# A change to a kernel

A Trainium2 kernel in raw Bass. Each change is traced through the code before it is run; then its result is given, and at the end why.

## The inputs

From the reference program:

~~~python
D_MODEL = 2048
BATCH = 1
SEQ = 256
DEPTH = 1
GRID_W = 64
CTX_LEN = 256
MIX_WIDTH = D_MODEL
DA_HEADS = 8
DA_QK_DIM = 64
DA_V_DIM = 2 * DA_QK_DIM
DA_WIDTH = DA_HEADS * DA_V_DIM
NA_HEADS = 8
NA_HEAD_DIM = 128
NA_WIDTH = NA_HEADS * NA_HEAD_DIM
NA_WIN_ROWS = 8
NA_WIN_COLS = 16
Q_BLOCK = 128
ROPE_BASE = 10000.0
NORM_EPS = 1e-6
SUBLN_EPS = 1e-5
IN_COLS = 4 * DA_WIDTH + 4 * NA_WIDTH
NA_OFF = 4 * DA_WIDTH
CHUNK = 64
D_MIX = D_MODEL
D_CONV = D_MIX // 2
D_MLSTM = D_MIX - D_CONV
CONV_K = 3
M_HEADS = 8
M_HEAD_DIM = D_MLSTM // M_HEADS
D_IN = 3 * D_CONV + 4 * D_MLSTM + 2 * M_HEADS
PEER_HEADS = 8
N_KEYS = 128
N_EXPERTS = N_KEYS * N_KEYS
PEER_TOPK = 16
PEER_QDIM = 256
PEER_HALF = PEER_QDIM // 2
PEER_BLOCK = 128
ALPHA = (2 * DEPTH) ** 0.25
BETA = (8 * DEPTH) ** -0.25
LN_EPS = 1e-5
_drawn_inputs = setup_inputs
def setup_inputs(seed=0):
    out = dict(first_inputs(seed))
    for name, value in second_inputs(seed + 1).items():
        if name != "x":
            out[name + "_2"] = value
    return out
def setup_inputs(seed=0):
    import zlib
    import numpy as np
    out = dict(_drawn_inputs(seed))
    spreads = {}
    factors = {'norm_g': 8.0,
     'b_mod': 3.572,
     'lam_q1': 8.0,
     'lam_k1': 8.0,
     'lam_q2': 3.851,
     'lam_k2': 8.0,
     'subln_g': 8.0,
     'rpb': 8.0,
     'ln_in_b_2': 4.67,
     'conv_b_2': 8.0,
     'mh_norm_g_2': 5.159,
     'ln1_b_2': 5.065,
     'ln2_b_2': 5.616}
    for name, (base, spread) in spreads.items():
        noise = np.random.default_rng([zlib.crc32(name.encode()), seed]).standard_normal(out[name].shape)
        drawn = base * np.exp(spread * noise) if base else spread * noise
        out[name] = __import__('jax').numpy.asarray(drawn.astype(out[name].dtype))
    for name, factor in factors.items():
        out[name] = (out[name] * factor).astype(out[name].dtype)
    return out
~~~

## The kernel

This version passes the check below. Parts that the changes do not touch are left out, as marked.

~~~python
import concourse.bass as bass
from concourse import mybir
from contextlib import ExitStack, contextmanager
T = 256
D = 2048
P = 128
KT = D // P
TT = T // P
WA = 1024
HEADS = 8
SLAB = 1024
LAMBDA_INIT = 0.2
MASKED = -1e30
# ... lines 14 to 20 stand in the diff
C_KEEP, C_ALL = 512, 1224
H_OFFSET = 212960
@contextmanager
def loop(eng, count, step=1):
    with eng.Fori(0, count // step) as i:
        yield i * step if step > 1 else i
def peer_block_kernel(nc, io):
    F, R = mybir.dt.float32, mybir.dt.float32r
# ... lines 29 to 32 left out
    ds = bass.ds
    ctx = ExitStack()
    def lasting_sem(name):
        return ctx.enter_context(nc.semaphore(name))
    used, to_clear = [], []
    def sem(name):
        used.append(nc.alloc_semaphore(name=name))
        return used[-1]
# ... lines 41 to 51 left out
    with ctx:
        def keep(name, shape, dt=F):
            return ctx.enter_context(nc.sbuf_tensor(name, shape, dt))
        raw = keep("raw", [P, NRAW, SLAB])
        w_hi = [keep(f"w_hi{i}", [P, SLAB], R) for i in range(2)]
        w_lo = [keep(f"w_lo{i}", [P, SLAB], R) for i in range(2)]
        raw_ready = [lasting_sem(f"raw_ready{i}") for i in range(NRAW)]
        hi_ready = lasting_sem("hi_ready")
        lo_ready = lasting_sem("lo_ready")
        multiplied = lasting_sem("multiplied")
        HALVES = [slice(0, SLAB // 2), slice(SLAB // 2, SLAB)]
        def halves(reg, m):
            return 2 * m if reg is None else reg * 2 + 2 * m
        def past(reg, n, scale=1):
            return n if reg is None else (reg if scale == 1 else reg * scale) + n
        def pairs(eng, before, body, items=2 * HEADS):
# ... lines 68 to 74 left out
        def wait_multiplied(eng, reg, n):
            eng.wait_ge(multiplied, halves(reg, n) + 4)
        passed = lasting_sem("passed")
        def raw_wait(eng, slab):
            reg, off = slab
            if reg is None:
                eng.wait_ge(raw_ready[off % NRAW], 16 * (off // NRAW + 1))
            else:
                eng.wait_ge(raw_ready[off % NRAW], reg * 4 + 16 * (off // NRAW + 1))
        def load_slabs(sp, src, base, first, last):
            def one(reg, off):
                n = base + off if reg is None else reg + (base + off)
                src_at = off if reg is None else reg + off
                if base + off >= NRAW:
                    sp.wait_ge(lo_ready, n * 2 - 2 * (NRAW - 1))
                sp.dma_start(raw[:, off % NRAW, :], src(src_at)).then_inc(raw_ready[off % NRAW], 16)
            if last - first <= NRAW:
                for off in range(first, last):
                    one(None, off)
                return
            with loop(sp, last - first, NRAW) as i:
                for s in range(NRAW):
                    one(i, first + s)
        def round_slab(act, reg, m):
            raw_wait(act, (reg, m))
            for x, half in enumerate(HALVES):
                act.wait_ge(multiplied, halves(reg, m) + (x + 1))
                act.activation(w_hi[m % 2][:, half], raw[:, m % NRAW, half], ACT.Copy).then_inc(hi_ready, 1)
        def split_slab(dve, reg, m):
            for x, half in enumerate(HALVES):
                dve.wait_ge(hi_ready, halves(reg, m) + (x + 1))
                dve.tensor_tensor(w_lo[m % 2][:, half], raw[:, m % NRAW, half], w_hi[m % 2][:, half].bitcast(F),
                                  ALU.subtract).then_inc(lo_ready, 1)
        def carry(eng):
            eng.sem_inc(passed, 1)
        def mm3(pe, out, lhs, rhs, start, stop):
            pe.matmul(out, lhs[0], rhs[0], start=start, stop=False)
            pe.matmul(out, lhs[0], rhs[1], start=False, stop=False)
            return pe.matmul(out, lhs[1], rhs[0], start=False, stop=stop)
# ... lines 114 to 133 left out
        PS = ctx.enter_context(nc.psum_tensor("PS", [P, 8, 512], F))
        cst = keep("cst", [P, C_KEEP])
        ident = cst[:, C_IDENT:C_IDENT + P]
        h_dram = nc.dram_tensor("h_dram", (P, TT, D), F, kind="Internal").ap()
        x_tok = io["x"].rearrange("(t p) d -> p t d", p=P)
        g_dram = nc.dram_tensor("g_dram", (N_KEYS * N_KEYS * T, 1), F, kind="Internal").ap()
        g_blank = g_dram.rearrange("(i n c) o -> i n (c o)", n=8, c=N_KEYS * T // 8)
        g_by_row = g_dram.rearrange("(i j t) o -> i j (t o)", j=N_KEYS, t=T)
        g_blanked = lasting_sem("g_blanked")
# ... lines 143 to 149 left out
        def chain(eng, name):
            if name not in chains:
                chains[name] = [sem(name), 0]
            def step(instruction):
                chains[name][1] += 1
                instruction.then_inc(chains[name][0], 1)
# ... lines 156 to 161 stand in the diff
        src_in2 = lambda n: io["w_in2_s"][n]
        src_out2 = lambda n: io["w_out2_s"][n]
        src_wq = lambda n: io["wq_s"][n]
        src_u = lambda n: io["u_s"][n]
        v_view = io["v"].rearrange("(i j) (a c) -> (j a) i c", j=N_KEYS, a=2)
# ... lines 167 to 173 stand in the diff
        def transpose_in(pe, src, sem_src, copied, done, banks=(0, 1)):
# ... lines 175 to 193 left out
        h_buf = nc.alloc_sbuf_tensor_at("h_buf", [P, TT, D], F, offset=H_OFFSET)
# ... lines 195 to 207 left out
        with ExitStack() as first:
            def buf(name, shape, dt=F, where=first):
                return where.enter_context(nc.sbuf_tensor(name, shape, dt))
            csta = buf("csta", [P, C_ALL - C_KEEP])
            perm = csta[:, C_PERM - C_KEEP:C_PERM - C_KEEP + P]
# ... lines 213 to 219 stand in the diff
            late = first.enter_context(ExitStack())
            x_hi = buf("x_hi", [P, KT, 2 * T], R, late)
            x_lo = buf("x_lo", [P, KT, 2 * T], R, late)
            with ExitStack() as ph:
                xs = buf("xs", [P, 4, D], F, ph)
                xT = buf("xT", [P, KT, 2 * T], F, ph)
# ... lines 226 to 249 stand in the diff
                        sp.dma_start(cin[:, :, :], io["c_cols"]).then_inc(c_in, 16)
                        load_slabs(sp, src_mod, 0, 0, NRAW)
                        load_slabs(sp, src_mod, 0, NRAW, N_MOD)
                        load_slabs(sp, src_a, base["a"], 0, NRAW)
                    @blk.gpsimd
                    def _(pool):
# ... lines 256 to 260 left out
                        with loop(pool, KT) as k:
                            pool.wait_ge(x_round, k + 1)
                            pool.tensor_tensor(x_lo[:, k, :], xT[:, k, :], x_hi[:, k, :].bitcast(F), ALU.subtract)
                    @blk.scalar
                    def _(act):
                        for t in range(4):
                            act.dma_start(xs[:, t, :], io["x" if t < 2 else "ctx"][(t % 2) * P:(t % 2 + 1) * P, :])\
# ... lines 268 to 291 stand in the diff
                        for k in range(0, KT, 2):
                            act.wait_ge(tr, k + 1)
# ... lines 294 to 338 stand in the diff
                               .then_inc(rms_asked, 1)
                        for t in range(4):
                            dve.wait_ge(rms_given, t + 1)
# ... lines 342 to 349 stand in the diff
                        step(dve.tensor_tensor(lamp[:, :, :], lamv[:, 0:4:2, :], lamv[:, 1:4:2, :], ALU.mult))
                        dve.tensor_reduce(lam[:, 0:2], lamp[:, :, :], X, ALU.add).then_inc(lam_asked, 1)
# ... lines 352 to 413 stand in the diff
                            for t in range(4):
                                if k == 0:
# ... lines 416 to 424 stand in the diff
                src = src_a if n == "a" else src_b
                acc_free, copied, permuted, perm_free = (sem(f"{x}_{n}") for x in ("acc_free", "copied", "permuted", "perm_free"))
                staged = buf(f"staged_{n}", [P, 2, T], F, ph)
                roped = buf(f"roped_{n}", [P, 2, 2, T], F, ph)
                with stage() as blk:
# ... lines 430 to 438 left out
                    def _(act):
                        act.sem_inc(acc_free, 2)
                        for part, dst, width in ((0, q_sb, T), (1, k_sb, 2 * T)):
                            m1 = m0 + 16 * part
                            with loop(act, HEADS, 2) as j:
                                for u in range(2):
# ... lines 445 to 447 left out
                                    if not rope:
                                        act.activation(dst[:, j + u, :], PS[:, u, 0:width], ACT.Copy).then_inc(acc_free, 1)
                                        continue
                                    act.wait_ge(perm_free, j + (8 * part + u + 1))
                                    if part:
                                        act.activation(dst[:, j + u, T:2 * T], PS[:, u, T:2 * T], ACT.Copy)
                                    act.activation(staged[:, u, :], PS[:, u, 0:T], ACT.Copy).then_inc(acc_free, 1)
                        for part, dst, nt in ((2, v_sb, 4), (3, g_sb, 2)):
# ... lines 456 to 462 stand in the diff
                                                       ACT.Copy if part == 2 else ACT.Silu)
                                i.then_inc(copied, 1)
                    @blk.vector
                    def _(dve):
                        if rope:
                            dve.sem_inc(perm_free, 2)
                        step = chain(dve, f"dve_{n}")
                        rotated = sem(f"rotated_{n}")
                        for part, dst in ((0, q_sb), (1, k_sb)):
                            m1 = m0 + 16 * part
                            with loop(dve, HEADS, 2) as j:
                                for s in range(4):
                                    split_slab(dve, j * 2, m1 + s + 1)
                                for u in range(2 if rope else 0):
                                    dve.wait_ge(permuted, j + (8 * part + u + 1))
                                    dve.tensor_tensor(roped[:, u, 0, :], staged[:, u, :], cos_t, ALU.mult)
                                    dve.tensor_tensor(roped[:, u, 1, :], PS[:, 2 + u, 0:T], sin_t, ALU.mult).then_inc(rotated, 1)
# ... lines 480 to 486 stand in the diff
                        for part, cols in ((0, slice(0, T)), (1, slice(0, 2 * T))):
                            m1 = m0 + 16 * part
                            with loop(pe, HEADS, 2) as j:
                                for u in range(2):
                                    pe.wait_ge(acc_free, j + (8 * part + u + 1))
# ... lines 492 to 497 left out
                        for part, nt in ((2, 4), (3, 2)):
                            for c in range(2):
                                m1 = m0 + 16 * part + 8 * c
# ... lines 501 to 509 left out
            def attend_a(q_sb, k_sb, v_sb, g_sb, ph):
# ... lines 511 to 513 left out
                at_ = buf("at_a", [P, 2, 512], F, ph)
                atT = buf("atT_a", [P, 2, 512], F, ph)
                sm = buf("sm_a", [P, 2, 12], F, ph)
                junk = buf("junk_a", [P, P], F, ph)
                ss = buf("ss", [P, 3, HEADS, TT], F, ph)
                sub_g = buf("sub_g", [P, P], F, ph)
                names = ("head_in", "scores", "mx", "nm", "exps", "recips", "recl", "p1s", "attn", "attnT", "attnT_sb",
                         "pv", "o_out", "o_squared", "sub_g_in", "weighted", "mean", "root", "root_r")
# ... lines 522 to 539 stand in the diff
                        stage_head(None, 0)
# ... lines 541 to 549 left out
                    def _(pe):
                        def score(reg, e):
# ... lines 552 to 556 left out
                            for i in range(2):
                                r = slice(64 * i, 64 * i + 64)
                                last = pe.matmul(PS[:, 2 * t + i, :], qs[r, w, t * P:(t + 1) * P], ks[r, w, :],
                                                 start=True, stop=True)
# ... lines 561 to 576 stand in the diff
                                head = e // 2 * P
                                feats = slice(head, head + P) if reg is None else ds(reg * P + head, P)
# ... lines 579 to 584 stand in the diff
                        def maxima(reg, e):
# ... lines 586 to 609 left out
                            weigh(None, 0)
# ... lines 611 to 616 stand in the diff
                        dve.wait_ge(weighted, 1)
# ... lines 618 to 626 left out
                    def _(act):
                        act.preload_act_table(ACT.Exp)
                        def exponentials(reg, e):
                            t = e % 2
                            act.wait_ge(nm, past(reg, e + 1, 2))
                            for i in range(2):
                                act.activation(pr[t][:, i, :], PS[:, 2 * t + i, :], ACT.Exp, bias=sm[:, t, 2 + i:3 + i],
                                               scale=0.125, accum_out=sm[:, t, 4 + i:5 + i]).then_inc(exps, 1)
# ... lines 635 to 641 stand in the diff
                            act.wait_ge(o_squared, past(reg, e + 1, 2))
                            act.activation(junk[:, :], PS[:, 6 + t, 0:P], ACT.Square,
                                           accum_out=ss[:, 0, past(reg, e // 2), t:t + 1]).then_inc(o_squared, 1)
                            act.activation(o_a[:, t, feats], PS[:, 6 + t, 0:P], ACT.Copy).then_inc(o_out, 1)
                            if reg is not None or e + 2 < 2 * HEADS:
                                exponentials(reg, e + 2)
                        def start():
                            exponentials(None, 0)
# ... lines 650 to 655 stand in the diff
                qs = buf("qs_b", [P, 2, T], F, ph)
                sc = buf("sc_b", [P, 2, 512], F, ph)
                at_ = buf("at_b", [P, 2, 512], F, ph)
                atT = buf("atT_b", [P, 2, 512], F, ph)
                sm = buf("sm_b", [P, 2, 4], F, ph)
                names = ("head_in", "scores", "biased", "mx", "exps", "recips", "attnT", "attnT_sb", "pv", "o_out")
                head_in, scores, biased, mx, exps, recips, attnT, attnT_sb, pv, o_out = (
                    sem("b_" + x) for x in names)
                scale = float(P) ** -0.5
                with stage() as blk:
# ... lines 666 to 709 left out
                        def add_bias(reg, e):
                            t = e % 2
                            dve.wait_ge(scores, past(reg, e + 1, 2))
                            dve.scalar_tensor_tensor(sc[:, t, 0:T], PS[:, t, 0:T], scale, bias[:, t, past(reg, e // 2), :],
                                                     ALU.mult, ALU.add)
                            dve.tensor_scalar(sc[:, t, T:2 * T], PS[:, t, T:2 * T], scale, None, ALU.mult).then_inc(biased, 1)
                            dve.wait_ge(biased, past(reg, e + 1, 2))
                            dve.tensor_reduce(sm[:, t, 0:1], sc[:, t, :], X, ALU.max, negate=True).then_inc(mx, 1)
# ... lines 718 to 731 left out
                    def _(act):
# ... lines 733 to 738 left out
                        def item(reg, e):
# ... lines 740 to 745 left out
                            feats = slice(head, head + P) if reg is None else ds(reg * P + head, P)
# ... lines 747 to 754 left out
            for n in ("a", "b"):
                with ExitStack() as ph:
                    q_sb = buf(f"q_{n}", [P, HEADS, T], F, ph)
                    k_sb = buf(f"k_{n}", [P, HEADS, 2 * T], F, ph)
                    v_sb = buf(f"v_{n}", [P, 4, WA], F, ph)
                    g_sb = buf(f"g_{n}", [P, TT, WA], F, ph)
# ... lines 761 to 767 stand in the diff
                                for r2 in range(2):
                                    r = 2 * t + r2
                                    pool.dma_start(bias[64 * r2:64 * r2 + 64, t, :, :],
# ... lines 771 to 782 stand in the diff
                        if n == "a":
                            attend_a(q_sb, k_sb, v_sb, g_sb, ph2)
# ... lines 785 to 787 left out
            with ExitStack() as ph:
# ... lines 789 to 792 left out
                diag = buf("diag", [P, 2, P], F, ph)
                tmp = buf("tmp1", [P, TT, 512], F, ph)
                junk = buf("junk1", [P, D], F, ph)
                tr, rnd, cp, diag_made, gate_mm, gate_out, xin, gated, resid, squared, asked, given, prod = (
# ... lines 797 to 799 left out
                with stage() as blk:
                    @blk.sync
                    def _(sp):
                        load_slabs(sp, src_out, base["out"], NRAW, N_OUT)
                        load_slabs(sp, src_in2, base["in2"], 0, NRAW)
# ... lines 805 to 811 stand in the diff
                    @blk.tensor
                    def _(pe):
                        both = [o_a, o_b]
                        for b in range(KT // 2):
                            if b >= 2:
                                pe.wait_ge(cp, b - 1)
                            for k in range(2):
                                for t in range(TT):
                                    kk = 2 * b + k
# ... lines 821 to 861 left out
                    def _(dve):
                        step = chain(dve, "dve_out1")
                        for b in range(KT // 2):
                            dve.wait_ge(rnd, b + 1)
# ... lines 866 to 876 stand in the diff
# ... lines 877 to 909 left out
        def buf2(name, shape, dt=F, where=second):
            return where.enter_context(nc.sbuf_tensor(name, shape, dt))
# ... lines 912 to 1329 left out
        def buf3(name, shape, dt=F, where=top):
            return where.enter_context(nc.sbuf_tensor(name, shape, dt))
        GB = 2
# ... lines 1333 to 1354 left out
        with ExitStack() as ph:
# ... lines 1356 to 1391 left out
            with stage() as blk:
                @blk.sync
                def _(sp):
# ... lines 1395 to 1400 left out
                    for t in range(TT):
                        sp.wait_ge(ready, t + 1)
                        sp.dma_start(io["out"][t * P:(t + 1) * P, :], hb[:, t, :]).then_inc(out_done, 16)
                    sp.wait_ge(out_done, 32)
# ... lines 1405 to 1411 stand in the diff
                            for t in range(TT):
                                pool.indirect_dma_start(g_dram, bass.IndirectOffsetOnAxis(spot[:, t, h, k:k + 1], 0),
                                                        gt[:, t, h, k:k + 1], None, compute_op=ALU.add).then_inc(scattered, 16)
# ... lines 1415 to 1598 left out
                def _(dve):
# ... lines 1600 to 1730 left out
                    wait_multiplied(dve, None, v0 + N_V)
                    for t in range(TT):
                        for c in range(4):
                            hh = hb[:, t, c * 512:(c + 1) * 512]
                            i = dve.scalar_tensor_tensor(hh, hh, ALPHA, PS[:, 4 * t + c, :], ALU.mult, ALU.add)
                        step(i)
                        norm_stats(dve, step, hb, t, asked)
# ... lines 1738 to 1744 stand in the diff
    import numpy as np
# ... lines 1746 to 1765 left out
def feature_slabs(w):
    import numpy as np
    n = w.shape[1] // P
    return np.ascontiguousarray(w.reshape(2, 8, P, n, P).transpose(3, 0, 2, 1, 4)).reshape(2 * n, P, SLAB)
def token_slabs(w):
    import numpy as np
    n = w.shape[1] // 512
    return np.ascontiguousarray(w.reshape(8, 2, P, n, 512).transpose(3, 0, 2, 1, 4)).reshape(8 * n, P, SLAB)
def cols(v):
    return v.reshape(-1, P).T
def lay_out(i):
    import numpy as np
    w_in, w2 = i["w_in"][0], i["w_in_2"][0]
# ... lines 1779 to 1784 stand in the diff
        "c_cols": np.stack([cols(i["c"][0]), cols(i["c_ctx"])], axis=2),
# ... lines 1786 to 1792 stand in the diff
        "final_g": i["final_g"][None], "ln_in_g": i["ln_in_g_2"][None], "ln_in_b": i["ln_in_b_2"][None],
        "w_in2_s": np.concatenate([conv, feature_slabs(w2[:, 3 * WA:5 * WA]), token_slabs(w2[:, 5 * WA:7 * WA])]),
# ... lines 1795 to 1809 left out
    arrays, io = {}, {}
# ... lines 1811 to 1813 left out
        io[name] = nc.dram_tensor(f"in_{name}", a.shape, mybir.dt.from_np(a.dtype), kind="ExternalInput").ap()
# ... lines 1815 to 1818 left out
~~~

## The check

Each version is built for the chip and then run in the instruction-level simulator with its race detector on. The run must end, and the outputs must be finite and agree with the reference within bounds. A version can fail by a data race, a semaphore race, a deadlock, NaN or inf, wrong values, a read of memory that it has not written, or a refusal by the build. The simulator fills memory that was never written with NaN and refuses most reads of bytes that still belong to an earlier tile. The race detector takes semaphore waits and drains, with what follows from them, as order. Queue order serves between TensorE's matmuls and transposes, except in the row-tile case below; on another engine it does not order a compute instruction's write after an earlier compute instruction's read, whatever the distance. It also counts as data races, when nothing orders them, two engines on one PSUM bank and 32-partition quadrant, reads included; two matmuls from different row tiles of one tiling mode into one bank and quadrant; and two Pool instructions in which different Q7 cores both read or both write the same 16 partitions, the cores being counted from each operand's start partition. A wait on an engine's compute instruction covers its earlier compute instructions. Most reads of SBUF or PSUM bytes last written under another tensor's name are refused, padding included.

## Change 1, to the kernel above

~~~diff
--- before.py
+++ after.py
@@ -14,7 +14,7 @@
 ALPHA = 2 ** 0.25
 N_KEYS = 128
 TOPK = 16
-N_MOD, N_WIN_A, N_WIN_B, N_OUT, N_WIN2, N_OUT2, N_WQ, N_U, N_V = 96, 64, 64, 32, 112, 32, 32, 256, 256
+N_MOD, N_WIN_A, N_GATE, N_WIN_B, N_OUT, N_WIN2, N_OUT2, N_WQ, N_U, N_V = 64, 64, 32, 64, 32, 112, 32, 32, 256, 256
 NRAW = 4
 C_IDENT, C_ONES, C_TRI, C_IOTA = 0, 128, 256, 384
 C_PERM, C_COS, C_SIN, C_NAMASK, C_EYE8 = 512, 640, 896, 1152, 1216
@@ -156,6 +156,7 @@
                 eng.wait_ge(chains[name][0], chains[name][1])
             return step
         src_mod = lambda n: io["w_mod_s"][n]
+        src_gate = lambda n: io["w_gate_s"][n]
         src_a = lambda n: io["w_in_a"][n]
         src_b = lambda n: io["w_in_b"][n]
         src_out = lambda n: io["w_out_s"][n]
@@ -167,7 +168,7 @@
         src_v = lambda n: v_view[n]
         base = {}
         at = 0
-        for name, n in (("mod", N_MOD), ("a", N_WIN_A), ("b", N_WIN_B), ("out", N_OUT), ("in2", N_WIN2),
+        for name, n in (("mod", N_MOD), ("a", N_WIN_A), ("gate", N_GATE), ("b", N_WIN_B), ("out", N_OUT), ("in2", N_WIN2),
                         ("out2", N_OUT2), ("wq", N_WQ), ("u", N_U), ("v", N_V)):
             base[name] = at
             at += n
@@ -213,7 +214,9 @@
             cos_t = csta[:, C_COS - C_KEEP:C_COS - C_KEEP + T]
             sin_t = csta[:, C_SIN - C_KEEP:C_SIN - C_KEEP + T]
             na_mask = csta[:, C_NAMASK - C_KEEP:C_NAMASK - C_KEEP + 64]
-            modT = buf("modT", [P, 96])
+            gateT = buf("gateT", [P, KT, 2])
+            csilu = buf("csilu", [P, KT, 2])
+            bm = buf("bm", [P, 48 + KT])
             lam = buf("lam", [P, 8])
             o_a = buf("o_a", [P, TT, WA])
             o_b = buf("o_b", [P, TT, WA])
@@ -226,24 +229,16 @@
                 junk = xT[:, 4:8, :].rearrange("p a b -> p (a b)")
                 cin = buf("cin", [P, KT, 2], F, ph)
                 cex = buf("cex", [P, KT, 2], F, ph)
-                csilu = buf("csilu", [P, KT, 2], F, ph)
-                cc = xT[:, 0:4, :].rearrange("p a (b w c) -> p (a b) w c", b=4, w=2)
-                cc_hi = buf("cc_hi", [P, KT, P], R, ph)
-                cc_lo = buf("cc_lo", [P, KT, P], R, ph)
-                mod_row = buf("mod_row", [P, 2, 512], F, ph)
-                bm = buf("bm", [P, 48 + KT], F, ph)
                 lamv = buf("lamv", [P, 4, 64], F, ph)
                 lamp = buf("lamp", [P, 2, 64], F, ph)
                 ms = buf("ms", [P, 4, 4], F, ph)
-                ab = buf("ab", [P, 2, KT], F, ph)
+                mk = buf("mk", [P, KT, 2, 2], F, ph)
+                ab = buf("ab", [P, KT, 2], F, ph)
                 x_in = [sem(f"x_in{i}") for i in range(4)]
                 c_in = sem("c_in")
-                exp_c, silu_c, cc_round, cc_split, sq, rms_asked, rms_given, normed = (
-                    sem(n) for n in ("exp_c", "silu_c", "cc_round", "cc_split", "sq", "rms_asked", "rms_given", "normed"))
-                tr, tr_out, row_free, row_in, mod_tr, mod_out, lam_asked, lam_given, affine, x_round = (
-                    sem(n) for n in ("tr", "tr_out", "row_free", "row_in", "mod_tr", "mod_out", "lam_asked", "lam_given",
-                                     "affine", "x_round"))
-                tr_outv = sem("tr_outv")
+                exp_c, silu_c, sq, rms_asked, rms_given, normed, tr, tr_out, tr_outv, lam_asked, lam_given, mod_out, affine, x_round = (
+                    sem(n) for n in ("exp_c", "silu_c", "sq", "rms_asked", "rms_given", "normed", "tr", "tr_out", "tr_outv",
+                                     "lam_asked", "lam_given", "mod_out", "affine", "x_round"))
                 with stage() as blk:
                     @blk.sync
                     def _(sp):
@@ -268,24 +263,12 @@
                                .then_inc(x_in[t], 16)
                         act.wait_ge(c_in, 16)
                         act.activation(cex[:, :, :], cin[:, :, :], ACT.Exp, scale=-1.0).then_inc(exp_c, 1)
-                        act.wait_ge(silu_c, 1)
-                        act.activation(cc_hi[:, :, :], cc[:, :, :, :].rearrange("p k w c -> p k (w c)"), ACT.Copy).then_inc(cc_round, 1)
-                        round_slab(act, None, 0)
-                        def copy_row(reg, tile):
-                            wait_multiplied(act, None if reg is None else reg * 16, 8 * tile + 8)
-                            act.wait_ge(row_free, tile + 1 if reg is None else reg * 2 + (tile + 1))
-                            act.activation(mod_row[:, tile % 2, :], PS[:, 6 + tile % 2, :], ACT.Copy).then_inc(row_in, 1)
-                        act.sem_inc(row_free, 2)
-                        for u in range(2):
-                            for g in range(8):
-                                round_slab(act, None, 8 * u + g + 1)
-                                if g % 4 == 3:
-                                    t = 2 * u + g // 4
-                                    act.wait_ge(x_in[t], 16)
-                                    if t:
-                                        act.wait_ge(sq, t)
-                                    act.activation(junk[:, :], xs[:, t, :], ACT.Square, accum_out=ms[:, t, 0:1]).then_inc(sq, 1)
-                            copy_row(None, u)
+                        act.sem_inc(hi_ready, 2 * N_MOD)
+                        for t in range(4):
+                            act.wait_ge(x_in[t], 16)
+                            if t:
+                                act.wait_ge(sq, t)
+                            act.activation(junk[:, :], xs[:, t, :], ACT.Square, accum_out=ms[:, t, 0:1]).then_inc(sq, 1)
                         for t in range(4):
                             act.wait_ge(rms_asked, t + 1)
                             act.activation(ms[:, t, 2:3], ms[:, t, 1:2], ACT.Sqrt).then_inc(rms_given, 1)
@@ -294,45 +277,18 @@
                             act.activation(xT[:, k, :], PS[:, k % 4, :], ACT.Copy).then_inc(tr_out, 1)
                         act.wait_ge(lam_asked, 1)
                         act.activation(lam[:, 2:4], lam[:, 0:2], ACT.Exp).then_inc(lam_given, 1)
-                        with loop(act, 3) as q:
-                            for u in range(2):
-                                for g in range(8):
-                                    round_slab(act, q * 16, 16 + 8 * u + g + 1)
-                                copy_row(q, 2 + u)
-                        with loop(act, 2) as q:
-                            def upper(k):
-                                act.wait_ge(affine, q * 8 + (k + 1))
-                                act.activation(x_hi[:, q * 8 + k, :], xT[:, q * 8 + k, :], ACT.Copy).then_inc(x_round, 1)
-                            for u in range(2):
-                                for g in range(8):
-                                    round_slab(act, q * 16, 64 + 8 * u + g + 1)
-                                    if g % 2 and 4 * u + g // 2:
-                                        upper(4 * u + g // 2 - 1)
-                                copy_row(q, 8 + u)
-                            upper(7)
+                        for k in range(KT):
+                            if k == KT - 1:
+                                round_slab(act, None, base["a"])
+                            act.wait_ge(affine, k + 1)
+                            act.activation(x_hi[:, k, :], xT[:, k, :], ACT.Copy).then_inc(x_round, 1)
                     @blk.vector
                     def _(dve):
                         step = chain(dve, "dve0")
                         dve.wait_ge(exp_c, 1)
                         step(dve.tensor_scalar(cex[:, :, :], cex[:, :, :], 1.0, None, ALU.add))
                         step(dve.reciprocal(cex[:, :, :], cex[:, :, :]))
-                        step(dve.tensor_tensor(csilu[:, :, :], cin[:, :, :], cex[:, :, :], ALU.mult))
-                        dve.tensor_copy(cc[:, :, :, :], csilu[:, :, :, None].broadcast_to([P, KT, 2, 64])).then_inc(silu_c, 1)
-                        dve.wait_ge(cc_round, 1)
-                        dve.tensor_tensor(cc_lo[:, :, :], cc[:, :, :, :].rearrange("p k w c -> p k (w c)"),
-                                          cc_hi[:, :, :].bitcast(F), ALU.subtract).then_inc(cc_split, 1)
-                        split_slab(dve, None, 0)
-                        mt = modT[:, :].rearrange("p (a w) -> p a w", w=2)
-                        def add_bias(reg, tile):
-                            n = tile + 1 if reg is None else reg * 2 + (tile + 1)
-                            at4 = slice(4 * tile, 4 * tile + 4) if reg is None else ds(reg * 8 + 4 * tile, 4)
-                            dve.wait_ge(mod_tr, n)
-                            both = PS[:, 4 + tile % 2, :].rearrange("p (a w c) -> p a w c", a=4, w=2)[:, :, :, 0]
-                            dve.tensor_tensor(mt[:, at4, :], both, bm[:, at4][:, :, None].broadcast_to([P, 4, 2]), ALU.add)\
-                               .then_inc(mod_out, 1)
-                        for u in range(2):
-                            for g in range(8):
-                                split_slab(dve, None, 8 * u + g + 1)
+                        dve.tensor_tensor(csilu[:, :, :], cin[:, :, :], cex[:, :, :], ALU.mult).then_inc(silu_c, 1)
                         for t in range(4):
                             dve.wait_ge(sq, t + 1)
                             dve.tensor_scalar(ms[:, t, 1:2], ms[:, t, 0:1], 1.0 / D, 1e-6, ALU.mult, ALU.add)\
@@ -342,8 +298,6 @@
                             step(dve.reciprocal(ms[:, t, 3:4], ms[:, t, 2:3]))
                             dve.tensor_scalar(xs[:, t, :], xs[:, t, :], ms[:, t, 3:4], None, ALU.mult).then_inc(normed, 1)
                         dve.wait_ge(small, 64)
-                        for u in range(2):
-                            add_bias(None, u)
                         for k in range(1, KT, 2):
                             dve.wait_ge(tr, k + 1)
                             dve.tensor_copy(xT[:, k, :], PS[:, k % 4, :]).then_inc(tr_outv, 1)
@@ -352,62 +306,41 @@
                         dve.wait_ge(lam_given, 1)
                         step(dve.tensor_tensor(lam[:, 4:5], lam[:, 3:4], lam[:, 2:3], ALU.subtract))
                         dve.tensor_scalar(lam[:, 7:8], lam[:, 4:5], -LAMBDA_INIT, None, ALU.add)
-                        with loop(dve, 3) as q:
-                            for g in range(16):
-                                split_slab(dve, q * 16, 16 + g + 1)
-                            for u in range(2):
-                                add_bias(q, 2 + u)
-                        dve.wait_ge(mod_out, 8)
                         dve.wait_ge(tr_out, KT // 2)
                         dve.wait_ge(tr_outv, KT // 2)
-                        for w in range(2):
-                            i = dve.scalar_tensor_tensor(ab[:, w, :], mt[:, 16:32, w], 1.0, bm[:, 48:48 + KT],
-                                                         ALU.add, ALU.mult)
-                        step(i)
-                        with loop(dve, 2) as q:
-                            for g in range(16):
-                                split_slab(dve, q * 16, 64 + g + 1)
-                                if g % 2:
-                                    k = g // 2
-                                    kk = q * 8 + k
-                                    for w in range(2):
-                                        part = xT[:, kk, w * T:(w + 1) * T]
-                                        i = dve.tensor_scalar(part, part, ab[:, w, ds(kk, 1)], mt[:, kk, w:w + 1],
-                                                              ALU.mult, ALU.add)
-                                    i.then_inc(affine, 1)
-                            for u in range(2):
-                                add_bias(q, 8 + u)
+                        biases = bm[:, 0:2 * KT].rearrange("p (a k) -> p k a", a=2)
+                        for k in range(KT):
+                            dve.wait_ge(lo_ready, 8 * (k + 1))
+                            i = dve.tensor_tensor(mk[:, k, :, :], PS[:, 4 + k % 4, 0:4].rearrange("p (a w) -> p a w", a=2),
+                                                  biases[:, k, :][:, :, None].broadcast_to([P, 2, 2]), ALU.add)
+                            i.then_inc(mod_out, 1)
+                            dve.wait_ge(mod_out, k + 1)
+                            step(dve.scalar_tensor_tensor(ab[:, k, :], mk[:, k, 1, :], 1.0,
+                                                          bm[:, 48 + k:49 + k].broadcast_to([P, 2]), ALU.add, ALU.mult))
+                            for w in range(2):
+                                part = xT[:, k, w * T:(w + 1) * T]
+                                i = dve.tensor_scalar(part, part, ab[:, k, w:w + 1], mk[:, k, 0, w:w + 1], ALU.mult, ALU.add)
+                            i.then_inc(affine, 1)
+                        split_slab(dve, None, base["a"])
                     @blk.tensor
                     def _(pe):
-                        pe.sem_inc(multiplied, 4)
-                        pe.wait_ge(cc_split, 1)
-                        def mod_pair(reg, pair):
-                            for u in range(2):
-                                tile = 2 * pair + u
-                                if pair:
-                                    pe.wait_ge(row_in, tile - 1 if reg is None else reg * 2 + (tile - 1))
-                                for g in range(8):
-                                    m = 8 * tile + g
-                                    for k in range(2):
-                                        pe.wait_ge(lo_ready, halves(None if reg is None else reg * 16, m) + (k + 1))
-                                        c = slice(k * 512, (k + 1) * 512)
-                                        kk = 2 * g + k
-                                        mm3(pe, PS[:, 6 + u, :], (cc_hi[:, kk, :], cc_lo[:, kk, :]),
-                                            (w_hi[m % 2][:, c], w_lo[m % 2][:, c]), kk == 0, kk == KT - 1).then_inc(multiplied, 1)
-                        def mod_transposes(reg, pair):
-                            for u in range(2):
-                                tile = 2 * pair + u
-                                pe.wait_ge(row_in, tile + 1 if reg is None else reg * 2 + (tile + 1))
-                                if pair:
-                                    pe.wait_ge(mod_out, tile - 1 if reg is None else reg * 2 + (tile - 1))
-                                for c in range(4):
-                                    last = pe.transpose(PS[:, 4 + u, c * P:(c + 1) * P], mod_row[:, u, c * P:(c + 1) * P], ident)
-                                last.then_inc(mod_tr, 1)
-                                pe.wait_ge(mod_tr, tile + 1 if reg is None else reg * 2 + (tile + 1))
-                                pe.sem_inc(row_free, 1)
-                        mod_pair(None, 0)
+                        pe.sem_inc(multiplied, 4 + 2 * N_MOD)
+                        pe.wait_ge(silu_c, 1)
+                        def shift_and_scale(k):
+                            if k >= 4:
+                                pe.wait_ge(mod_out, k - 3)
+                            for a in range(2):
+                                for half in range(2):
+                                    m = 4 * k + 2 * a + half
+                                    raw_wait(pe, (None, m))
+                                    for j in range(8):
+                                        last = pe.matmul(PS[:, 4 + k % 4, 2 * a:2 * a + 2], raw[:, m % NRAW, j * P:(j + 1) * P],
+                                                         csilu[:, 8 * half + j, :], start=(half == 0 and j == 0),
+                                                         stop=(half == 1 and j == 7))
+                                    last.then_inc(lo_ready, 2)
+                        for k in range(4):
+                            shift_and_scale(k)
                         pe.wait_ge(small, 64)
-                        mod_transposes(None, 0)
                         for k in range(KT):
                             if k >= 4:
                                 pe.wait_ge(tr_out if k % 2 == 0 else tr_outv, k // 2 - 1)
@@ -416,9 +349,8 @@
                                     pe.wait_ge(normed, t + 1)
                                 last = pe.transpose(PS[:, k % 4, t * P:(t + 1) * P], xs[:, t, k * P:(k + 1) * P], ident)
                             last.then_inc(tr, 1)
-                        with loop(pe, 5) as q:
-                            mod_pair(q, 1)
-                            mod_transposes(q, 1)
+                        for k in range(4, KT):
+                            shift_and_scale(k)
             def project(half_name, q_sb, k_sb, v_sb, g_sb, rope, nxt, ph, more_loads):
                 n = half_name
                 m0 = base[n]
@@ -456,7 +388,8 @@
                             for c in range(2):
                                 m1 = m0 + 16 * part + 8 * c
                                 for g in range(8):
-                                    round_slab(act, None, m1 + g + 1)
+                                    if n == "b" or m1 + g + 1 < m0 + N_WIN_A:
+                                        round_slab(act, None, m1 + g + 1)
                                 wait_multiplied(act, None, m1 + 8)
                                 for t in range(nt):
                                     i = act.activation(dst[:, t, c * 512:(c + 1) * 512], PS[:, 4 * ((c + 1) % 2) + t, :],
@@ -480,7 +413,7 @@
                                     dve.wait_ge(rotated, j + (8 * part + u + 1))
                                     dve.tensor_tensor(dst[:, j + u, 0:T], roped[:, u, 0, :], roped[:, u, 1, :], ALU.add)\
                                        .then_inc(perm_free, 1)
-                        for g in range(32):
+                        for g in range(32 if n == "b" else 31):
                             split_slab(dve, None, m0 + 32 + g + 1)
                     @blk.tensor
                     def _(pe):
@@ -522,18 +455,16 @@
                 (head_in, scores, mx, nm, exps, recips, recl, p1s, attn, attnT, attnT_sb, pv, o_out, o_squared, sub_g_in,
                  weighted, mean, root, root_r) = (
                     sem("a_" + x) for x in names)
-                blank = sem("a_blank")
+                g0 = base["gate"]
                 with stage() as blk:
                     @blk.sync
                     def _(sp):
-                        sp.wait_ge(blank, 1)
-                        sp.dma_start(g_blank, h_buf[:, :, :].rearrange("p t d -> p (t d)")[:, None, :]
-                                     .broadcast_to([P, 8, TT * D])).then_inc(g_blanked, 16)
+                        load_slabs(sp, src_gate, base["gate"], NRAW, N_GATE)
+                        load_slabs(sp, src_b, base["b"], 0, NRAW)
                     @blk.gpsimd
                     def _(pool):
                         clear_last_stage(pool)
                         pool.dma_start(sub_g[:, :], bcast(io["subln_g"])).then_inc(sub_g_in, 16)
-                        pool.memset(h_buf[:, :, :], 0.0).then_inc(blank, 1)
                         def stage_head(reg, n):
                             pool.tensor_copy(qs[:, n % 2, :], q_sb[:, past(reg, n), :])
                             pool.tensor_copy(ks[:, n % 2, :], k_sb[:, past(reg, n), :]).then_inc(head_in, 1)
@@ -561,16 +492,27 @@
                             last.then_inc(scores, 1)
                         def start():
                             pe.sem_inc(o_out, 2)
+                            pe.sem_inc(multiplied, 2 * N_GATE)
                             score(None, 0)
                             score(None, 1)
+                        def gate_slab(reg, e, half):
+                            r4 = None if reg is None else reg * 4
+                            raw_wait(pe, (r4, g0 + 2 * e + half))
+                            at = slice(2 * e, 2 * e + 2) if reg is None else ds(r4 + 2 * e, 2)
+                            for j in range(8):
+                                last = pe.matmul(PS[:, 5, at], raw[:, (2 * e + half) % NRAW, j * P:(j + 1) * P],
+                                                 csilu[:, 8 * half + j, :], start=(half == 0 and j == 0),
+                                                 stop=(half == 1 and j == 7))
+                            last.then_inc(lo_ready, 2)
                         def item(reg, e):
                             t = e % 2
                             pe.wait_ge(attn, past(reg, e + 1, 2))
                             for c in range(4):
-                                last = pe.transpose(PS[:, 4 + t, c * P:(c + 1) * P], at_[:, t, c * P:(c + 1) * P], ident)
+                                last = pe.transpose(PS[:, 4, c * P:(c + 1) * P], at_[:, t, c * P:(c + 1) * P], ident)
                             last.then_inc(attnT, 1)
                             if reg is not None or e + 2 < 2 * HEADS:
                                 score(reg, e + 2)
+                            gate_slab(reg, e, 0)
                             pe.wait_ge(attnT_sb, past(reg, e + 1, 2))
                             pe.wait_ge(o_out, past(reg, e + 1, 2))
                             for c in range(4):
@@ -579,6 +521,7 @@
                                 last = pe.matmul(PS[:, 6 + t, 0:P], atT[:, t, c * P:(c + 1) * P], v_sb[:, c, feats],
                                                  start=(c == 0), stop=(c == 3))
                             last.then_inc(pv, 1)
+                            gate_slab(reg, e, 1)
                         pairs(pe, start, item)
                     @blk.vector
                     def _(dve):
@@ -611,6 +554,10 @@
                         pairs(dve, start, item)
                         dve.wait_ge(o_squared, 1 + 2 * HEADS)
                         dve.wait_ge(o_out, 2 + 2 * HEADS)
+                        dve.wait_ge(lo_ready, 2 * base["b"])
+                        dve.tensor_tensor(gateT[:, :, :], PS[:, 5, 0:2 * KT].rearrange("p (k w) -> p k w", w=2),
+                                          bm[:, 32:48][:, :, None].broadcast_to([P, KT, 2]), ALU.add)
+                        split_slab(dve, None, base["b"])
                         part = (1.0 - LAMBDA_INIT) ** 2
                         dve.tensor_scalar(ss[:, 1, :, :], ss[:, 0, :, :], 1.0 / P / part, 1e-5 / part, ALU.mult, ALU.add)\
                            .then_inc(mean, 1)
@@ -635,7 +582,7 @@
                         def item(reg, e):
                             t = e % 2
                             act.wait_ge(attnT, past(reg, e + 1, 2))
-                            act.activation(atT[:, t, :], PS[:, 4 + t, :], ACT.Copy).then_inc(attnT_sb, 1)
+                            act.activation(atT[:, t, :], PS[:, 4, :], ACT.Copy).then_inc(attnT_sb, 1)
                             act.wait_ge(pv, past(reg, e + 1, 2))
                             head = e // 2 * P
                             feats = slice(head, head + P) if reg is None else ds(reg * P + head, P)
@@ -650,6 +597,8 @@
                             exponentials(None, 1)
                             act.sem_inc(o_squared, 1)
                         pairs(act, start, item)
+                        act.sem_inc(hi_ready, 2 * N_GATE)
+                        round_slab(act, None, base["b"])
                         act.wait_ge(mean, 1)
                         act.activation(ss[:, 0, :, :], ss[:, 1, :, :], ACT.Sqrt).then_inc(root, 1)
             def attend_b(q_sb, k_sb, v_sb, g_sb, bias, ph):
@@ -761,7 +710,7 @@
                     bias = None
                     if n == "b":
                         bias = buf("bias", [P, TT, HEADS, T], F, ph)
-                        bias_in = sem("bias_in")
+                        bias_in, blank = sem("bias_in"), sem("blank")
                     def more_loads(pool):
                         if n == "b":
                             for t in range(TT):
@@ -771,12 +720,16 @@
                                                    io["rpb_e"][:, :, (7 - r) * 64:(11 - r) * 64].rearrange("h j c -> j h c"))\
                                         .then_inc(bias_in, 16)
                             pool.wait_ge(bias_in, 64)
+                            pool.memset(h_buf[:, :, :], 0.0).then_inc(blank, 1)
+                            pool.wait_ge(blank, 1)
+                            for c in range(8):
+                                pool.dma_start(g_blank[:, c, :], h_buf[:, :, :].rearrange("p t d -> p (t d)")).then_inc(g_blanked, 16)
                             m = na_mask[:, None, :].broadcast_to([P, 4, 64])
                             for t in range(TT):
                                 for h in range(HEADS):
                                     b = bias[:, t, h, :].rearrange("p (r c) -> p r c", c=64)
                                     pool.tensor_tensor(b, b, m, ALU.add)
-                    nxt = (src_b, base["b"]) if n == "a" else (src_out, base["out"])
+                    nxt = (src_gate, base["gate"]) if n == "a" else (src_out, base["out"])
                     with ExitStack() as ph2:
                         project(n, q_sb, k_sb, v_sb, g_sb, n == "a", nxt, ph2, more_loads)
                     with ExitStack() as ph2:
@@ -805,7 +758,7 @@
                     @blk.gpsimd
                     def _(pool):
                         clear_last_stage(pool)
-                        pool.wait_ge(g_blanked, 16)
+                        pool.wait_ge(g_blanked, 128)
                         pool.dma_start(h_buf[:, :, :], x_tok).then_inc(xin, 16)
                         for i, name in enumerate(("final_g", "ln_in_g", "ln_in_b")):
                             pool.dma_start(par[i][:, :], bcast(io[name])).then_inc(xin, 16)
@@ -866,11 +819,10 @@
                             s = slice(2 * b, 2 * b + 2)
                             dve.tensor_tensor(oc_lo[:, s, :], PS[:, b % 2, :].rearrange("p (k t) -> p k t", k=2),
                                               oc_hi[:, s, :].bitcast(F), ALU.subtract).then_inc(cp, 1)
-                        mt = modT[:, :].rearrange("p (a w) -> p a w", w=2)
                         for b in range(KT):
                             if b >= 2:
                                 dve.wait_ge(gate_mm, b - 1)
-                            dve.tensor_scalar(diag[:, b % 2, :], ident, mt[:, 32 + b, 0:1], None, ALU.mult).then_inc(diag_made, 1)
+                            dve.tensor_scalar(diag[:, b % 2, :], ident, gateT[:, b, 0:1], None, ALU.mult).then_inc(diag_made, 1)
                         dve.sem_inc(gated, 2)
                         dve.wait_ge(gate_out, 4)
                         dve.wait_ge(xin, 64)
@@ -1405,7 +1357,7 @@
                 @blk.gpsimd
                 def _(pool):
                     clear_last_stage(pool)
-                    pool.wait_ge(g_blanked, 16)
+                    pool.wait_ge(g_blanked, 128)
                     for h in range(HEADS):
                         pool.wait_ge(g_ready, h // GH + 1)
                         for k in range(TOPK):
@@ -1738,7 +1690,7 @@
                     for t in range(TT):
                         norm_apply(dve, step, hb, t, given, 0, par[0], par[1]).then_inc(ready, 1)
         top.close()
-NAMES = ["x", "ctx", "c_cols", "consts", "mod_cols", "lam_in", "w_mod_s", "w_in_a", "w_in_b", "rpb_e", "subln_g",
+NAMES = ["x", "ctx", "c_cols", "consts", "mod_cols", "lam_in", "w_mod_s", "w_gate_s", "w_in_a", "w_in_b", "rpb_e", "subln_g",
          "w_out_s", "final_g", "ln_in_g", "ln_in_b", "w_in2_s", "conv_cols", "w_gate_cols", "b_gate", "mh_g", "w_out2_s",
          "ln1_g", "ln1_b", "wq_s", "keys", "u_s", "v", "ln2_g", "ln2_b"]
 def constants():
@@ -1779,6 +1731,7 @@
     pad = np.pad(i["rpb"][0], ((0, 0), (0, 0), (48, 48)))
     rpb_e = np.stack([pad[:, :, 63 - j:127 - j] for j in range(64)], axis=1).reshape(HEADS, 64, 15 * 64)
     half = lambda o: np.concatenate([feature_slabs(w_in[:, o:o + 2 * WA]), token_slabs(w_in[:, o + 2 * WA:o + 4 * WA])])
+    mod = feature_slabs(i["w_mod"][0]).reshape(3, KT, 2, P, SLAB).transpose(1, 0, 2, 3, 4)
     conv = feature_slabs(w2[:, 0:3 * WA]).reshape(3, 8, 2, P, SLAB).transpose(1, 0, 2, 3, 4).reshape(48, P, SLAB)
     return {
         "x": i["x"][0], "ctx": i["ctx"][0],
@@ -1786,7 +1739,7 @@
         "consts": constants(),
         "mod_cols": np.concatenate([cols(i["b_mod"][0]), cols(i["norm_g"][0])], axis=1),
         "lam_in": np.concatenate([i["lam_q1"][0], i["lam_k1"][0], i["lam_q2"][0], i["lam_k2"][0]])[None],
-        "w_mod_s": token_slabs(i["w_mod"][0]),
+        "w_mod_s": mod[:, 0:2].reshape(N_MOD, P, SLAB), "w_gate_s": mod[:, 2].reshape(N_GATE, P, SLAB),
         "w_in_a": half(0), "w_in_b": half(4 * WA),
         "rpb_e": rpb_e, "subln_g": i["subln_g"],
         "w_out_s": token_slabs(i["w_out"][0]),
~~~

### Trace

1. Hunks in order.
- Constants: `N_MOD` 96→64, new `N_GATE` 32, `src_gate`. Bases become mod 0, a 64, gate 128, b 160, out 224.
- `modT` is replaced by `gateT`; `csilu` and `bm` move to the `first` scope; `mk`, `ab` are new or reshaped; the semaphore list is trimmed.
- Stage 0 ACT: slab rounding goes, `sem_inc(hi_ready, 128)`, squares, 16 `x_hi` copies, `round_slab(64)`.
- Stage 0 DVE: per k, `mk` from PS bank `4+k%4`, then `ab`, affine on `xT`, `split_slab(64)`.
- Stage 0 PE: `sem_inc(multiplied, 132)`, fp32 matmuls from `raw` into banks 4–7, `lo_ready += 2` per slab.
- `project` a: the last `round_slab` and `split_slab` are skipped.
- `attend_a`: SP loads gate and b slabs; blanking removed; gate matmuls into bank 5; transposes always into bank 4; `gateT` formed; slab 160 rounded and split.
- Blanking moves to `more_loads` of b: 8 DMAs, waits become 128.
- `diag` reads `gateT`; host layouts change.

2. Stage 0 counts. PE adds 2 to `lo_ready` per slab: 8(k+1) after group k, 128 at the end. SP loading slab n waits `2n-6`, so slab n−4 is consumed: n=4 waits 2, n=63 waits 120, a-slabs 64..67 wait 122..128. `round_slab(64)` waits `raw_ready[0]>=272` and `multiplied>=129,130`; the value is 132. `hi_ready` is 128, then 129, 130, which `split_slab(64)` waits for. Its `lo_ready` increments follow DVE's wait for 128 at k=15. Only PE increments before then, so each wait has one source.

3. Can stage 0 deadlock? PE runs groups 0..3 with no `mod_out` wait, then the transposes (`normed`, `tr_out`, `tr_outv`), none of which need `mod_out`. DVE enters the k loop after its `tr` copies. Group 4 waits `mod_out>=1`, given by DVE at k=0 after `lo_ready>=8`. Group 15 waits 12. ACT's `round_slab` at k=15 needs slab 64, hence `lo_ready>=122`, which PE reaches without ACT's `x_hi` copies. No cycle forms.

4. Banks 4–7 in stage 0. Group k writes bank `4+k%4`; DVE reads it after `lo_ready>=8(k+1)`; group k+4 waits `mod_out>=k+1`. While DVE reads bank k%4, PE is at most on k+3, a different bank. Two groups, a=0 at columns 0:2 and a=1 at 2:4, share a bank. The Trainium skill, "PSUM — Partial Sum Buffer", says `first_mm` clears bits, not data; a=0 is finished before a=1 starts, so its sums remain.

5. Values. `feature_slabs` of `w_mod` (6144 columns, n=48) gives slab index 2·tile+half, contraction row `half*1024+j*128+p`. The reshape (3,16,2) and transpose give (k,a,half), so m=`4k+2a+half`, matching PE; `csilu[:, 8*half+j, :]` is the matching column. `biases[p,k,a]=bm[a*16+k]` is shift for a=0, scale for a=1, as `mt[:,kk]` and `mt[:,16:32]` were. Gate bias `bm[:,32:48]` agrees. Operands are both fp32 in SBUF, output [128,2] in PSUM; the kernel already has fp32 matmuls on `qs`, `ks`.

6. Neighbours in stage 0. `mk` write is followed by `wait_ge(mod_out,k+1)`, `ab` by `step`. `junk` aliases `xT[:,4:8]`; ACT's Sqrt waits `rms_asked`, which follows `sq`, and DVE's copies follow `tr`, which follows `normed` for all four t. `csilu` reaches PE by `silu_c`; `bm` by `small>=64`. The removed waits belong to removed buffers or to removed or replaced uses of `raw`, `w_hi`, `w_lo` and `PS`.

7. Project a. m1 for part 3, c=1 is 64+48+8=120; g=7 gives 128, not below 128, so it is skipped. DVE splits 97..127. End values: `hi_ready`=256, `lo_ready`=256, `multiplied`=132+128=260. Gate slabs 0..3 (n=128..131) wait 250..256. `wait_multiplied(128)` needs 260. All met. The SP lines of `project` are left out.

8. Gate counts in `attend_a`. `multiplied` becomes 324; `round_slab(160)` needs 321, 322. `hi_ready` becomes 320 after `pairs`, then 321, 322. `lo_ready` reaches 256+64=320=`2*base["b"]`. The body of `pairs` is left out; `past(reg,e+1,2)` shows reg counts pairs of items. With r4=4·reg, item e=0 half 0 waits `raw_ready[0] >= 16reg+16*33`; slab 128+4reg is load number 33+reg of slot 0. Columns `4reg+2e` run to 30:32. SP's loop waits `2n-6` as in step 2; b slabs 160..163 wait 314..320.

9. Bank 5. PE alone writes it until `lo_ready` is 320; each group's half 0 and half 1 have no other bank-5 `start` between them, since transposes now use bank 4 and pv uses 6+t. DVE reads after `lo_ready>=320`. `gateT` has no increment, but the later `then_inc(mean)` on DVE covers it, and its reader is in a later stage.

10. Bank 4 is now single. Is the transpose of item e+1 ordered after ACT's read for item e? PE in item e does `wait_ge(attnT_sb, e+1)` before pv, and ACT increments `attnT_sb` on the copy from `PS[:,4,:]`. Item e+1's transposes come later in PE's stream. That wait closes it.

11. Does `w_hi[0]` for slab 160 get overwritten under a reader, given the early `sem_inc(multiplied,64)`? Its last readers are slab 126's matmuls in the previous stage, and ACT has waited on PE semaphores such as `pv` since. `raw` slot 0 for slab 160 is loaded after `lo_ready>=314`, the completion of slab 156. Slab 164 waits 322, after the split.

12. Blanking. `h_buf` sits at offset 212960, 16384 bytes, up to 229344. Does the memset in phase b hit live tiles? Bytes per partition: `raw` 16384, `w_hi`/`w_lo` 16384, `cst` 2048, `csta` 2848, `gateT`+`csilu`+`bm`+`lam` 544, `o_a`/`o_b` 16384, `x_hi`/`x_lo` 65536: 120128. q, k, v, g add 8192+16384+16384+8192=49152; `bias` 16384; `staged_b` 2048, `roped_b` 4096. Sum 191808. The Trainium skill, "SBUF — State Buffer", reserves 16 KiB of descriptor scratch; if it lies below, the top is 208192, 4768 bytes under 212960. Left-out lines may hold further lasting buffers.

13. The blanking DMAs may still read `h_buf` during `attend_b`. Its printed buffers total 2048+12288+32=14368, giving 185664+14368+16384=216416 if scratch lies below, plus any at a left-out line. That would pass 212960 and overlap `at`/`atT_b` with `h_buf`. Test against the passing code: `attend_a` held at least 169280 + `at_`, `atT` 8192, small buffers about 1300, `pr` 8192, `qs` 2048, `ks` 4096 ≈ 193100, with scratch 209500, under the offset while blanking. So the passing code fits either way and does not settle the position. `late` is a separate stack, opened last, which cannot close beneath the q/k/v/g tiles in stack order.

14. So 216416 stands if allocation starts above the scratch. `H_OFFSET` equals 208 KiB − 32 and ends 32 bytes below 224 KiB, so the top is not scratch; the scratch lies below. Then `attend_b` starts at 202048: `qs_b` to 204096 (more with a left-out `ks`), `sc_b` 208192, `at_b` 212288, `atT_b` to 216384, overlapping `h_buf`. ACT writes `atT_b` in `attend_b`. Nothing printed waits `g_blanked` before the out stage, so eight 2 MiB DMAs reading those bytes are unordered with these writes, unless the stage end drains DMAs; `stage()` is left out, and the lasting `g_blanked` with later waits exists for DMAs that outlive a stage.

15. Weighing. Counts, banks and layouts close. The overlap of `atT_b` with `h_buf` rests on the byte sum and is unordered against the blanking reads. The DMAs are issued early in project b, so their reads come first and the later write is the conflict. Forecast: a data race, with a pass possible if left-out lines place or drain differently.

Verdict before the run: it fails with a data race (chance of passing: 42 in 100).

### Result

The version passed the check. It also gave the right result on a Trainium2 chip.

## Why change 1 passed

A near version failed with a data race:

~~~text
PsumBankConflict: PSUM bank conflict (core 0): DVE READ(PS) and the earlier PE WRITE(PS) both use PSUM bank 6, partitions 0-31, and nothing orders them: the earlier instruction is PE instruction #211 and engine DVE is only synchronized with PE instructions through #192.
Prior Instruction I-657 :  PE Matmult out=[dt.float32@PS_set+3090:[[4096, 128], [1, 2]]] in=[dt.float32@csilu_set+4:[[32, 128], [1, 2]], dt.float32@raw_set+2304:[[4096, 128], [1, 128]]] start_tensor_calc=False stop_tensor_calc=False tile_size=(128, 128) tile_position=(0, 0) 
[cut]
~~~

From that version to this one (the hunks that bear on the fault; 5 others are left out):

~~~diff
--- before.py
+++ after.py
@@ -312,5 +312,5 @@
                         for k in range(KT):
                             dve.wait_ge(lo_ready, 8 * (k + 1))
-                            i = dve.tensor_tensor(mk[:, k, :, :], PS[:, 6 + k % 2, 4 * k:4 * k + 4].rearrange("p (a w) -> p a w", a=2),
+                            i = dve.tensor_tensor(mk[:, k, :, :], PS[:, 4 + k % 4, 0:4].rearrange("p (a w) -> p a w", a=2),
                                                   biases[:, k, :][:, :, None].broadcast_to([P, 2, 2]), ALU.add)
                             i.then_inc(mod_out, 1)
@@ -328,4 +328,6 @@
                         pe.wait_ge(silu_c, 1)
                         def shift_and_scale(k):
+                            if k >= 4:
+                                pe.wait_ge(mod_out, k - 3)
                             for a in range(2):
                                 for half in range(2):
@@ -333,5 +335,5 @@
                                     raw_wait(pe, (None, m))
                                     for j in range(8):
-                                        last = pe.matmul(PS[:, 6 + k % 2, 4 * k + 2 * a:4 * k + 2 * a + 2], raw[:, m % NRAW, j * P:(j + 1) * P],
+                                        last = pe.matmul(PS[:, 4 + k % 4, 2 * a:2 * a + 2], raw[:, m % NRAW, j * P:(j + 1) * P],
                                                          csilu[:, 8 * half + j, :], start=(half == 0 and j == 0),
                                                          stop=(half == 1 and j == 7))
~~~

The riskiest place is stage 0, where PE fills shift and scale columns in PSUM while DVE reads earlier ones into `mk`. The rule comes from the message and from the Trainium skill, "PSUM — Partial Sum Buffer": two engines on one bank and quadrant collide, even at disjoint columns.

The near version used `PS[:, 6 + k % 2, 4 * k:4 * k + 4]` and PE had no wait on `mod_out`. Offset 3090 is bank 6 (3072) plus column 18, so k=4, a=1. `raw` offset 2304 is slot 2 plus j=2, which is slab 18, and `csilu` offset 4 agrees. Four groups of 32 matmuls and 64 transposes make 192, and this matmul is the 19th of group 4, which gives #211. DVE was ordered only through the last transpose and was reading bank 6, likely for k=0. The near version on a chip: not run.

This version rotates over `4 + k % 4` and adds `if k >= 4: pe.wait_ge(mod_out, k - 3)`. Group 4 enters bank 4 only after DVE's read for k=0 has incremented `mod_out`. While DVE reads for k, PE is at most on group k+3, in another bank. In the other direction, `dve.wait_ge(lo_ready, 8 * (k + 1))` holds the read until group k is complete.

The trace in hindsight. Step 4 closed the real risk. Steps 13 and 14 built a false one, which step 15 made the forecast: "That would pass 212960 and overlap `at`/`atT_b` with `h_buf`." The arithmetic is right, but it assumes stacked allocation with `x_hi` and `x_lo` still live, and a stage end that orders no DMA. The stage end was not checked.

Step 13 tested the passing kernel at `attend_a` only. In that kernel the blanking DMA also read `h_buf`, and its first printed wait, `pool.wait_ge(g_blanked, 16)`, came after `attend_b`. With `modT` and `lam` at 416 bytes instead of 544, the same sum ends `atT_b` at 216256, still past 212960. The passing kernel ran without such a race, but its DMA was issued by SP and the new ones by Pool, so its pass alone does not show which assumption is false. What protects this version, placement or the stage end, is not printed, and its run reported no such race.

Step 14's "more with a left-out `ks`" is also wrong: `qs_b` directly follows `def attend_b`.

To carry over. When a DMA that outlives its stage is moved, compare its issuing engine and the span from its issue to its first completion wait before and after the change, and test a suspected overlap against every stage that the old span covered. When PE fills a PSUM bank piecewise while another engine reads it, check for a wait in each direction per bank, since disjoint columns do not separate the engines.
